# A change to a kernel

A Trainium2 kernel in raw Bass for eight cores. Each change is traced through the code before it is run; then its result is given, and at the end why.

## The inputs

From the reference program:

~~~python
D_MODEL = 1024
BATCH = 8
SEQ = 8192
DEPTH = 2
DEC_BATCH = 32
DEC_SEQ = 64
PAST_LEN = 4096
CHUNK = 64
MLP_CHUNK = 128
HEAD_DIM = 64
D_A = 512
N_HEADS_A = D_A // HEAD_DIM
D_B = 256
POOL_WINDOWS = (2, 4, 8, 16)
N_POOL_GROUPS = len(POOL_WINDOWS)
POOL_GROUP_DIM = D_B // N_POOL_GROUPS
POOL_STATE = max(POOL_WINDOWS) - 1
D_C = 256
N_HEADS_C = D_C // HEAD_DIM
CONV_W = 3
D_MIX = D_A + D_B + D_C
D_IN = 2 * D_A + D_B + 3 * D_C
D_FF = -(-8 * D_MODEL // (3 * 256)) * 256
ALPHA = (2 * DEPTH) ** 0.25
BETA = (8 * DEPTH) ** -0.25
LN_EPS = 1e-5
kernel_name = 'hybrid_stream_gmlp_pool_shortconv_step'
def setup_inputs(seed: int = 0) -> dict:
    key = jax.random.key(seed)
    ks = jax.random.split(key, 24)
    f32 = jnp.float32
    nrm = lambda k, shp, sc: jax.random.normal(k, shp, f32) * sc
    return {
        'x_prompt': nrm(ks[0], (BATCH, SEQ, D_MODEL), 1.0),
        'x_sample': nrm(ks[1], (DEC_BATCH, DEC_SEQ, D_MODEL), 1.0),
        'state_pool': nrm(ks[2], (DEPTH, DEC_BATCH, POOL_STATE, D_B), 1.0),
        'state_conv': nrm(ks[3], (DEPTH, DEC_BATCH, CONV_W - 1, D_C), 1.0),
        'ln_mix_g': 1.0 + nrm(ks[4], (DEPTH, D_MODEL), 0.02),
        'ln_mix_b': nrm(ks[5], (DEPTH, D_MODEL), 0.02),
        'w_in': nrm(ks[6], (DEPTH, D_MODEL, D_IN), D_MODEL ** -0.5),
        'v_norm_g': 1.0 + nrm(ks[7], (DEPTH, D_A), 0.02),
        'v_norm_b': nrm(ks[8], (DEPTH, D_A), 0.02),
        'w_spatial': nrm(ks[9], (DEPTH, N_HEADS_A, MLP_CHUNK, MLP_CHUNK), MLP_CHUNK ** -0.5),
        'b_spatial': 1.0 + nrm(ks[10], (DEPTH, N_HEADS_A, MLP_CHUNK), 0.02),
        'w_pool': nrm(ks[11], (DEPTH, N_POOL_GROUPS, POOL_GROUP_DIM, POOL_GROUP_DIM), POOL_GROUP_DIM ** -0.5),
        'pool_scale': 1.0 + nrm(ks[12], (DEPTH, D_B), 0.1),
        'conv_w': nrm(ks[13], (DEPTH, CONV_W, D_C), CONV_W ** -0.5),
        'w_out': nrm(ks[14], (DEPTH, D_MIX, D_MODEL), BETA * D_MIX ** -0.5),
        'ln_ffn_g': 1.0 + nrm(ks[15], (DEPTH, D_MODEL), 0.02),
        'ln_ffn_b': nrm(ks[16], (DEPTH, D_MODEL), 0.02),
        'w_gate': nrm(ks[17], (DEPTH, D_MODEL, D_FF), D_MODEL ** -0.5),
        'w_up': nrm(ks[18], (DEPTH, D_MODEL, D_FF), D_MODEL ** -0.5),
        'w_down': nrm(ks[19], (DEPTH, D_FF, D_MODEL), BETA * D_FF ** -0.5),
    }
~~~

## The kernel

This version passes the check below. Parts that the changes do not touch are left out, as marked.

~~~python
import collections
import contextlib
import numpy as np
import concourse.bass as bass
import concourse.mybir as mybir
from concourse.bass_utils import run_bass_kernel_spmd
F32 = mybir.dt.float32
BF16 = mybir.dt.bfloat16
F16 = mybir.dt.float16
AF = mybir.ActivationFunctionType
ALU = mybir.AluOpType
D = 1024
DFF = 2816
NK = 8
# ... lines 15 to 36 left out
class Sched:
# ... lines 38 to 44 left out
    def add(self, eng, fn, reads=(), writes=(), dma_chan=None):
        op = _Op(eng, fn, dma_chan is not None, dma_chan)
        op.idx = self.n
        self.n += 1
        deps = {}
        res = self.res
        def dep(o, raw):
            if (not o.is_dma) and (not op.is_dma) and o.eng == op.eng and op.eng == "pe":
                return
            deps[o.idx] = o
        for k in reads:
            st = res.get(k)
            if st is None:
                st = res[k] = [{}, {}]
            for o in st[0].values():
                dep(o, True)
        for k in writes:
            st = res.get(k)
            if st is None:
                st = res[k] = [{}, {}]
            for o in st[1].values():
                dep(o, False)
            for o in st[0].values():
                dep(o, False)
        tok = ("dma", dma_chan) if op.is_dma else eng
        for k in reads:
            res[k][1][tok] = op
        for k in writes:
            st = res[k]
            if st[1]:
                st[0] = {tok: op}
                st[1] = {}
            else:
                st[0][tok] = op
        op.deps = list(deps.values())
        if op.is_dma:
            c = self.chan_count.get(dma_chan, 0) + 1
            self.chan_count[dma_chan] = c
            op.sig = c
        self.ops[eng].append(op)
        return op
    def _plan_waits(self):
# ... lines 87 to 89 left out
        for op in allops:
            Ke = K[op.eng]
            need = {}
            for d in op.deps:
# ... lines 94 to 98 left out
                if cur is None or cur[0] < val:
# ... lines 100 to 125 left out
    def emit(self, final_wait_eng="sp"):
# ... lines 127 to 139 left out
        chans = sorted(self.chan_count.keys(), key=str)
        with contextlib.ExitStack() as st:
            esem = {e: st.enter_context(nc.semaphore("s_" + e)) for e in self.ENGS}
            csem = {}
            for i, c in enumerate(chans):
# ... lines 145 to 170 left out
class Bg:
# ... lines 172 to 175 left out
    def add(self, task):
        self.tasks.append(task)
    def _step(self):
        task = self.tasks[0]
        kind, cost, fn = task.steps.pop(0)
        if fn is not None:
# ... lines 182 to 209 left out
class Ring:
    def __init__(self, seq, slots, issue):
        self.seq, self.issue = seq, issue
        self.free = collections.deque(slots)
# ... lines 214 to 216 left out
    def fill(self):
# ... lines 218 to 222 left out
        if self.heir is not None and self.at == len(self.seq):
# ... lines 224 to 256 left out
class View:
    def __init__(self, group, which, after):
        self.group, self.which, self.after = group, which, after
# ... lines 260 to 262 left out
    def done(self):
        g = self.group
        low = min(g.at)
        if self.after is not None:
            self.after(g.ring.live[g.at[self.which] - low])
# ... lines 268 to 272 left out
        self.ring, self.at = ring, [0] * n
def shared_views(ring, n, after):
    g = Group(ring, n)
    return [View(g, i, after[i] if i < len(after) else None) for i in range(n)]
class Slot:
    def __init__(self, ap, keys, name, lasting):
        self.ap, self.keys, self.name, self.lasting = ap, keys, name, lasting
def build(npt):
    nc = bass.Bass("TRN2", target_bir_lowering=False)
    def din(name, shape):
        return nc.dram_tensor(name, shape, F32, kind="ExternalInput").ap()
    def dout(name, shape):
        return nc.dram_tensor(name, shape, F32, kind="ExternalOutput").ap()
    xp = din("xp", [npt, 128, NK, 512])
    xs = din("xs", [128, NK, 256])
    spool = din("spool", [2, 128, 2, 60])
    sconv = din("sconv", [2, 128, 2, 8])
    pvec = din("pvec", [128, 2 * P_LAYER])
    vrow = din("vrow", [2, 2, 512])
    wpk = din("wpk", [2, NUNIT, 128, 2048])
    wst = din("wst", [2, 128, 8, 128])
    bsp = din("bsp", [2, 2, 4, 128])
    wpl = din("wpl", [2, 64, 4, 64])
    cst = din("cst", [128, 34])
    yp = dout("yp", [npt, 128, NK, 512])
    ys = dout("ys", [128, NK, 256])
    o_pool_p = dout("o_pool_p", [2, 128, 2, 15])
    o_pool_s = dout("o_pool_s", [2, 128, 2, 60])
    o_conv_p = dout("o_conv_p", [2, 128, 2, 2])
# ... lines 302 to 308 stand in the diff
    xsreg = sb("xsreg", [128, 6144], BF16)
    big = sb("big", [128, 22528], BF16)
    xrA = sb("xrA", [128, NK, 512], F32)
    xrB = sb("xrB", [128, NK, 512], F32)
    xtA = sb("xtA", [128, NK, 512], BF16)
    xtB = sb("xtB", [128, NK, 512], BF16)
    vn = sb("vn", [128, 4, 512], BF16)
    xbuf = sb("xbuf", [128, 2, 528], F32)
    zscr = sb("zscr", [128, 2, 528], F32)
    zbuf = sb("zbuf", [128, 2, 516], F32)
    ybuf = sb("ybuf", [128, 2, 512], F32)
    cat = sb("cat", [128, NK, 512], BF16)
    sscr = sb("sscr", [128, 2, 512], F32)
    S1b = sb("S1", [128, 2, 512], F32)
    S2b = sb("S2", [128, 2, 512], F32)
    sq = sb("sq", [128, 2, 512], F32)
    shl = sb("shl", [128, 4, 512], BF16)
    mu = sb("mu", [128, 512], F32)
    rsd = sb("rsd", [128, 512], F32)
    wsT0 = sb("wsT0", [128, 16, 128], BF16)
    bmat0 = sb("bmat0", [128, 8, 128], F32)
    ones = sb("ones", [128, 128], BF16)
    cst_sb = sb("cst_sb", [128, 34], F32)
    pv = sb("pv", [128, 2 * P_LAYER], F32)
    av = sb("av", [128, 2 * P_LAYER], F32)
    a0 = sb("a0", [128, 2], F32)
    epst = sb("epst", [128, 1], F32)
    cbp = sb("cbp", [128, 3, 8], F32)
    cbh = sb("cbh", [128, 2, 4], BF16)
# ... lines 338 to 352 left out
    xrS = xsreg[:, 0:4096].bitcast(F32).rearrange("p (d t) -> p d t", d=NK)
    xtS = xsreg[:, 4096:6144].rearrange("p (d t) -> p d t", d=NK)
# ... lines 355 to 359 left out
    catB = big[:, O_CB:O_CB + 4096].rearrange("p (k t) -> p k t", k=NK)
# ... lines 361 to 371 left out
    S = Sched(nc)
    bg = Bg()
    st = {"pr": 0, "ln": None, "par": 0, "sc": 0, "tb": 0, "sg": 0, "s1": None, "late": None, "xs": None, "s3": None, "gu": None, "owner": [None, None]}
    held_banks = set()
    bank_age = list(range(8))
    def alloc1():
        b = next(b for b in bank_age if b not in held_banks)
        bank_age.remove(b)
        bank_age.append(b)
        return b
    def let_go(b):
        held_banks.discard(b)
        bank_age.remove(b)
        bank_age.append(b)
    def PS(b):
        return ("ps", b)
    class Tile:
        def __init__(self, kind, t, xr, xt, name):
            self.kind, self.t, self.xr, self.xt, self.name = kind, t, xr, xt, name
            self.T = 256 if kind == "s" else 512
            self.nch = self.T // 128
            self.xin = xs if kind == "s" else xp[t]
            self.yout = ys if kind == "s" else yp[t]
            self.task = None
            self.cat = catB if name == "B" and t == 1 else cat
        def CT(self, k):
            return G(O_CB + k * 512, O_CB + (k + 1) * 512) if self.cat is catB else [("cat", k)]
        def XR(self, d):
            return ("xr", self.name, d)
        def XT(self, k):
            return ("xt", self.name, k)
# ... lines 403 to 411 stand in the diff
    gcat = [cat[:, i:i + 2, :].rearrange("p a b -> p (a b)").bitcast(F32).rearrange("p (n c) -> p n c", n=2) for i in (4, 6)]
    gvn = [vn[:, i:i + 2, :].rearrange("p a b -> p (a b)").bitcast(F32).rearrange("p (n c) -> p n c", n=2) for i in (0, 2)]
    GCK = [[("cat", i), ("cat", i + 1)] for i in (4, 6)]
    GVK = [[("vn", i), ("vn", i + 1)] for i in (0, 2)]
    def pdma(fn, reads=(), writes=(), eng="sp"):
        st["pr"] += 1
        return S.add(eng, fn, reads=list(reads), writes=list(writes), dma_chan=("pr", st["pr"]))
    slots = [Slot(ring[:, i, :], [("ring", i)], i, True) for i in range(10)]
    start_slot = Slot(big[:, 15360:17408], G(15360, 17408), "e", False)
    late_slots = [Slot(xsreg[:, 0:2048], [SM.XR(d) for d in range(4)], 10, True),
                  Slot(xsreg[:, 2048:4096], [SM.XR(d) for d in range(4, 8)], 11, True),
                  Slot(xsreg[:, 4096:6144], [SM.XT(d) for d in range(8)], 12, True)]
    out_slots = [Slot(big[:, i * 2048:(i + 1) * 2048], G(i * 2048, (i + 1) * 2048), "o%d" % i, False) for i in range(4)]
    def cast_load(unit, slot):
        l, ui = unit
        S.add("pool", lambda e: e.dma_start(out=slot.ap, in_=wpk[l, ui]), writes=slot.keys, dma_chan=("cw", slot.name))
    def write_back(unit, slot):
        l, ui = unit
        S.add("sp", lambda e: e.dma_start(out=wbf[l, ui, :, 0:2048], in_=slot.ap), reads=slot.keys,
              writes=[("wbf", l, ui)], dma_chan=("wb", slot.name))
    def ring_load(unit, slot):
        kind, l, ui = unit
        if kind == "m":
            S.add("sp", lambda e: e.dma_start(out=slot.ap, in_=wbf[l, ui, :, 0:2048]), reads=[("wbf", l, ui)], writes=slot.keys,
                  dma_chan=("w", slot.name))
        elif kind == "g":
            pr, q = ui
            a, b = 2 * q, min(2 * q + 2, 7)
            S.add("sp", lambda e: e.dma_start(out=slot.ap[:, 0:(b - a) * 1024].rearrange("p (q c) -> p q c", c=1024), in_=wgu[l, pr, :, a:b, :]),
                  reads=[("wgu", l, pr, x, n) for x in range(a, b) for n in range(2)], writes=slot.keys, dma_chan=("w", slot.name))
        else:
            a, b = 16 * ui, min(16 * ui + 16, NDN)
            S.add("sp", lambda e: e.dma_start(out=slot.ap[:, 0:(b - a) * 128], in_=wdn[l, :, a * 128:b * 128]),
                  reads=[("wdn", l, q) for q in range(a, b)], writes=slot.keys, dma_chan=("w", slot.name))
# ... lines 446 to 448 left out
    def prep(unit, slot):
# ... lines 450 to 458 left out
        sub(H[2], Q[1], Q[0], tk, slot.keys)
        sub(H[0], Q[3], H[2], tk, slot.keys + tk)
        sub(H[1], Q[3], Q[1], tk, slot.keys)
        sub(H[3], Q[2], H[0], tk, slot.keys + tk)
        runs = []
        for i, (n, k) in enumerate(c4):
# ... lines 465 to 468 left out
        for r, (n, k0, i0, cnt) in enumerate(runs):
            c0 = (n % 2) * 1408 + k0 * 128
            for part, (p0, p1), src, rk in (("t", (1, 4), raw[:, 0:1536].rearrange("p (q c) -> p q c", q=3), tk),
                                            ("u", (5, 6), raw[:, 1536:2048].rearrange("p (q c) -> p q c", q=1), tk),
                                            ("b", (4, 7), slot.ap[:, 1024:2048].rearrange("p (q c) -> p q c", q=2), slot.keys),
                                            ("a", (0, 1), slot.ap[:, 0:512].rearrange("p (q c) -> p q c", q=1), slot.keys)):
# ... lines 475 to 482 left out
    def prep_pair(unit, slot):
        l, ui = unit
        pr, n = divmod(ui - U_GU - PAIR0, 2)
# ... lines 486 to 491 left out
        sub(H[2], Q[2], Q[0], slot.keys)
        sub(H[0], Q[3], H[2], slot.keys + tk)
        sub(H[1], Q[3], Q[2], slot.keys)
        sub(H[3], Q[1], H[0], slot.keys + tk)
        quads = slot.ap.rearrange("p (q c) -> p q c", q=4)
        rows = raw.rearrange("p (q c) -> p q c", q=4)
        for part, (p0, p1, step), src, rk in (("t", (1, 4, 1), rows[:, 0:3, :], tk), ("u", (5, 6, 1), rows[:, 3:4, :], tk),
                                              ("b", (4, 7, 2), quads[:, 1::2, :], slot.keys), ("a", (0, 1, 1), quads[:, 0:1, :], slot.keys)):
            ch = ("pt", buf, part, 0) if part in "tu" else ("pb", slot.name, part, 0)
            S.add("sp", lambda e, src=src, p0=p0, p1=p1, step=step: e.dma_start(
                out=wgu[l, pr, :, p0:p1:step, n * 512:(n + 1) * 512], in_=src), reads=rk,
                writes=[("wgu", l, pr, p, n) for p in range(p0, p1, step)], dma_chan=ch)
    def paired(ui):
        return U_GU + PAIR0 <= ui < U_GU + PAIR0 + GP
# ... lines 506 to 513 left out
    def load_xt(tl, ks=range(0, NK, 2)):
        for k in ks:
            S.add("pool", lambda e, k=k: e.dma_start(out=tl.xt[:, k:k + 2, :], in_=tl.xin[:, k:k + 2, :]),
                  writes=[tl.XT(k), tl.XT(k + 1)], dma_chan=("xt", tl.name, k))
    def load_xr(tl, after=()):
        for k in range(0, NK, 2):
            S.add("sp", lambda e, k=k: e.dma_start(out=tl.xr[:, k:k + 2, :], in_=tl.xin[:, k:k + 2, :]),
                  reads=list(after), writes=[tl.XR(k), tl.XR(k + 1)], dma_chan=("xr", tl.name, k))
# ... lines 522 to 536 left out
    sring = Ring(s_seq, slots + [start_slot], cast_load)
    order = steady_order(npt, GP)
    seq, plan = [], []
    def take(units):
        at = len(seq)
        seq.extend(units)
        return list(range(at, len(seq)))
    def dn_units(l, p):
        return [("d", l, j) for j in range(-(-22 * p // 16), -(-22 * (p + 1) // 16))]
    def pair_units(l, ps=range(GP // 2)):
        return [("g", l, (p, q)) for p in ps for q in range(4)]
    for o in order:
        l = o[2]
        if o[0] == "in":
            plan.append([take(("m", l, u) for u in range(U_V0, U_OUT))])
        elif o[0] == "out":
            plan.append([take(("m", l, u) for u in range(U_OUT, U_GU))])
        elif o[0] == "gu":
            plan.append([take(pair_units(l) if o[3] == 0 else [("m", l, U_GU + f) for f in GU_ORDER[o[3]:o[4]]])])
        else:
            pd, pg = [], []
            for p in range(14):
                pd += take(dn_units(l, p))
                if o[3] is not None:
                    pg += take(pair_units(o[3][1], [j for j, g in enumerate(DN_GAPS) if g == p]))
            plan.append([pd, pg])
    mring = Pool(seq, ring_load)
    def load_wst(l):
        S.add("pool", lambda e: e.dma_start(out=wsT0[:, 8 * l:8 * l + 8, :], in_=wst[l]), writes=[("wsT", l)], dma_chan=("ws", l, 0))
    def load_wst1(l):
        for gg in range(2):
# ... lines 568 to 598 stand in the diff
        pdma(lambda e, gg=gg: e.dma_start(out=ybuf[gg * 64:(gg + 1) * 64, 0, :].rearrange("p (a b) -> p a b", a=4)[:, :, gg * 64:(gg + 1) * 64],
                                          in_=wpl[gg]), reads=[("ybuf", 0)], writes=[("wpl", gg)])
    def load_state(l):
        S.add("sp", lambda e: e.dma_start(out=stin[:], in_=spool[l]), writes=["stin"], dma_chan="si1")
        S.add("sp", lambda e: e.dma_start(out=stin2[:], in_=sconv[l]), writes=["stin2"], dma_chan="si2")
        for i in range(2):
            S.add("sp", lambda e, i=i: e.dma_start(out=sscr[:, i, :], in_=vrow[l, i:i + 1, :].broadcast_to([128, 512])),
                  writes=[("sscr", i)], dma_chan=("svr", i))
    def load_bm(l):
        for hh in range(2):
            pr = slice(hh * 64, (hh + 1) * 64)
            pdma(lambda e, hh=hh, pr=pr: e.dma_start(
                out=bmat0[pr, 4 * l:4 * l + 4, :], in_=bsp[l, hh].unsqueeze(0).broadcast_to([64, 4, 128])), writes=[("bm0", l, hh)])
            for half in range(2):
                pdma(lambda e, hh=hh, pr=pr, half=half: e.dma_start(
# ... lines 614 to 624 stand in the diff
        S.add("dve", lambda e, li=li, sc=sc: e.tensor_scalar(out=wpT[:, li, :], in0=ybuf[:, 0, li * 128:(li + 1) * 128], scalar1=sc, scalar2=None,
                                                             op0=ALU.mult), reads=["pv", ("ybuf", 0), ("wpl", 0), ("wpl", 1)], writes=K_WP)
    def bias_sums():
        for i, c in enumerate((8, P_GF + 8, P_LAYER + 8)):
            av8 = av[:, c:c + 8]
            S.add("dve", lambda e, i=i, a=av8: e.tensor_tensor(out=cbp[:, i, 0:4], in0=a[:, 0:4], in1=a[:, 4:8], op=ALU.add), reads=["av"], writes=["cbp"])
        for w in (2, 1):
            S.add("dve", lambda e, w=w: e.tensor_tensor(out=cbp[:, :, 0:w], in0=cbp[:, :, 0:w], in1=cbp[:, :, w:2 * w], op=ALU.add), reads=["cbp"], writes=["cbp"])
        S.add("dve", lambda e: e.tensor_copy(out=cbh[:, 0, 0:3], in_=cbp[:, :, 0]), reads=["cbp"], writes=["cbh"])
        S.add("dve", lambda e: e.tensor_tensor(out=cbh[:, 1, 0:3], in0=cbp[:, :, 0], in1=cbh[:, 0, 0:3], op=ALU.subtract), reads=["cbp", "cbh"], writes=["cbh"])
    def bias_totals():
        b = alloc1()
        for q in range(2):
            S.add("pe", lambda e, q=q: e.matmul(ps[:, b, 0:3], lhsT=ones[:], rhs=cbh[:, q, 0:3], start=(q == 0), stop=(q == 1)),
                  reads=["ones", "cbh"], writes=[PS(b)])
        S.add("act", lambda e: e.activation(out=cb[:, 0:3], in_=ps[:, b, 0:3], func=AF.Copy, scale=1.0 / D), reads=[PS(b)], writes=["cb"])
    def bias_total(which, l):
        if which == "mix" and l == 0:
            return a0[:, 1:2], "a0"
        i = 2 * l if which == "ffn" else 1
        return cb[:, i:i + 1], "cb"
    def bm_of(l, var):
        return (bmat1 if var else bmat0), (K_BM1 if var else [("bm", l, 0)])
    def bm_loads(l, var):
        return [("bm1", l, hh, half) for hh in range(2) for half in range(2)] if var else [("bm0", l, hh) for hh in range(2)]
    def clear_ws(l):
        S.add("dve", lambda e: e.memset(wsT0[64:128, 8 * l:8 * l + 8, 0:64], 0.0), writes=WS(l, 0))
    def fold_v_bias(l, var):
# ... lines 653 to 671 left out
    def accx(tl, which, l, d, src, rk, lo=0, hi=None):
        ag, _, key = residual(which, l)
        xr = tl.xr[:, d, lo:tl.T if hi is None else hi]
        S.add("dve", lambda e: e.scalar_tensor_tensor(out=xr, in0=xr, scalar=ag(d), in1=src, op0=ALU.mult, op1=ALU.add),
              reads=rk + [tl.XR(d), key], writes=[tl.XR(d)])
    def flush(only=None):
        if st["late"] is not None and (only is None or st["late"] is only):
            st["late"]()
            st["late"] = None
    def stats(tl, which, l, d, first):
        T = tl.T
        _, ab, key = residual(which, l)
        xr = tl.xr[:, d, 0:T]
        par = st["par"]
        S1, S2, k1, k2 = S1b[:, par, 0:T], S2b[:, par, 0:T], ("S1", par), ("S2", par)
        if first:
            owner = st["owner"][par]
            if owner is not None:
# ... lines 690 to 693 left out
        S.add("act", lambda e: e.activation(out=o2, in_=xr, func=AF.Square, bias=ab(d)), reads=[tl.XR(d), key], writes=[ko])
        flush()
        if first:
            st["s1"] = (xr, tl.XR(d))
        else:
            other, ok = st["s1"] or (S1, k1)
            st["s1"] = None
            S.add("pool", lambda e: e.tensor_tensor(out=S1, in0=other, in1=xr, op=ALU.add), reads=[tl.XR(d), ok], writes=[k1])
# ... lines 702 to 705 left out
    def ln_task(tl, which, l):
        T = tl.T
# ... lines 708 to 715 left out
        def split(i):
            src, sk = (S1b[:, par, 0:T], ("S1", par)) if i == 0 else (S2b[:, par, 0:T], ("S2", par))
            def f():
                S.add("act", lambda e: e.copy(out=shl[:, 2 * i, 0:T], in_=src), reads=[sk], writes=[("shl", 2 * i)])
# ... lines 720 to 735 left out
        def norm(d):
            xr = tl.xr[:, d, 0:T]
            g = pv[:, g0 + d:g0 + d + 1]
            b_ = pv[:, g0 + 8 + d:g0 + 8 + d + 1]
            def f():
                S.add("dve", lambda e: e.scalar_tensor_tensor(out=xr, in0=xr, scalar=ab(d), in1=mu[:, 0:T], op0=ALU.add, op1=ALU.subtract),
                      reads=[tl.XR(d), key, "mu"], writes=[tl.XR(d)])
                S.add("dve", lambda e: e.tensor_tensor(out=xr, in0=xr, in1=rsd[:, 0:T], op=ALU.mult), reads=[tl.XR(d), "rsd"], writes=[tl.XR(d)])
                if final:
                    S.add("act", lambda e: e.activation(out=xr, in_=xr, func=AF.Identity, scale=g, bias=b_), reads=[tl.XR(d), "pv"], writes=[tl.XR(d)])
                    if d % 2:
                        S.add("sp", lambda e: e.dma_start(out=tl.yout[:, d - 1:d + 1, :], in_=tl.xr[:, d - 1:d + 1, 0:T]),
                              reads=[tl.XR(d - 1), tl.XR(d)], dma_chan=("xr", tl.name, d - 1))
                else:
                    S.add("act", lambda e: e.activation(out=tl.xt[:, d, 0:T], in_=xr, func=AF.Identity, scale=g, bias=b_),
                          reads=[tl.XR(d), "pv"], writes=[tl.XT(d)])
# ... lines 752 to 755 left out
        steps += [("d", 1.35, norm(d)) for d in range(NK)]
        if final and tl.kind == "p" and tl.t + 2 < npt:
            steps += [("t", 4.0 if tl.t else 9.0, None), ("d", 0.0, lambda: load_xr(P[tl.t + 2]))]
# ... lines 759 to 764 left out
    def stage_in(tl, l, W):
        sample = tl.kind == "s"
        T, nch = tl.T, tl.nch
# ... lines 768 to 781 left out
        def v_part(c, kc):
            u, b = u0 if kc < 4 else u1, vb[c]
            S.add("pe", lambda e: e.matmul(
                ps[:, b, :], lhsT=tl.xt[:, kc, c * 128:(c + 1) * 128], rhs=u.ap[:, (kc % 4) * 512:(kc % 4 + 1) * 512],
                start=(kc == 0), stop=(kc == 7)), reads=[tl.XT(kc)] + u.keys, writes=[PS(b)])
        for kc in range(6):
            for c in range(nch):
                v_part(c, kc)
            if kc % 2:
                yield 0.43 * nch, 0.0
        for c in range(nch):
# ... lines 793 to 797 left out
            yield 0.43, 0.9
        W.done()
        W.done()
        if tl is P[0] and l == 0:
# ... lines 802 to 825 left out
        if sample:
            for j in range(2):
                S.add("act", lambda e, j=j: e.copy(out=xbuf[:, j, 0:LP].rearrange("p (s q) -> p s q", s=4)[:, :, 0:15],
                                                   in_=stin[:, j, :].rearrange("p (s q) -> p s q", s=4)), reads=["stin"], writes=[("xbuf", j)])
                S.add("act", lambda e, j=j: e.copy(out=zbuf[:, j, 0:LC].rearrange("p (s q) -> p s q", s=4)[:, :, 0:2],
                                                   in_=stin2[:, j, :].rearrange("p (s q) -> p s q", s=4)), reads=["stin2"], writes=[("zbuf", j)])
        else:
            S.add("act", lambda e: e.copy(out=xbuf[:, :, 0:15], in_=ptail[:, l, :, :]), reads=["ptail%d" % l], writes=[("xbuf", 0), ("xbuf", 1)])
            S.add("act", lambda e: e.copy(out=zbuf[:, :, 0:2], in_=ctail[:, l, :, :]), reads=["ctail%d" % l], writes=[("zbuf", 0), ("zbuf", 1)])
        def fm_group(j):
            u = W.unit(0)
            b = alloc1()
            for kc in range(NK):
                S.add("pe", lambda e, kc=kc, b=b, w=u.ap: e.matmul(ps[:, b, 0:T], lhsT=w[:, kc * 256 + j * 128:kc * 256 + (j + 1) * 128],
                                                                   rhs=tl.xt[:, kc, 0:T], start=(kc == 0), stop=(kc == 7)),
                      reads=[tl.XT(kc)] + u.keys, writes=[PS(b)])
            return b
        dt = 1.73 * T / 512
        A, B = zscr[:, 0, :], zscr[:, 1, :]
        AK, BK = ("zscr", 0), ("zscr", 1)
        LO, HI, ALL = slice(0, 64), slice(64, 128), slice(0, 128)
        def pool_sums(j):
            X, XK = xbuf[:, j, :], ("xbuf", j)
            def add(o, ok, i, ik, at, sh, pr=ALL):
                S.add("pool", lambda e: e.tensor_tensor(out=o[pr, at:LP], in0=i[pr, at:LP], in1=i[pr, at - sh:LP - sh], op=ALU.add),
                      reads=[ik], writes=[ok])
            add(A, AK, X, XK, 1, 1)
            if j == 0:
                add(B, BK, A, AK, 3, 2, HI)
            else:
                add(B, BK, A, AK, 3, 2)
                add(A, AK, B, BK, 7, 4)
                add(B, BK, A, AK, 15, 8, HI)
        def pool_diff(j):
            X, XK = xbuf[:, j, :], ("xbuf", j)
            for pr, src, sk in ((LO, A, AK), (HI, B, BK)):
# ... lines 862 to 871 left out
        for j in range(2):
            b = fm_group(j)
            S.add("act", lambda e, j=j, b=b: e.copy(out=xb_valid(j), in_=seg(ps[:, b, 0:T])), reads=[PS(b)], writes=[("xbuf", j)])
            yield dt, 0.0
        pool_sums(0)
        W.done()
        if sample:
            for j in range(2):
                S.add("act", lambda e, j=j: e.copy(out=sto[:, j, :].rearrange("p (s q) -> p s q", s=4), in_=xb_valid(j)[:, :, 49:64]),
                      reads=[("xbuf", j)], writes=["sto"])
            S.add("sp", lambda e: e.dma_start(out=o_pool_s[l], in_=sto[:]), reads=["sto"], dma_chan="so1")
        else:
            S.add("act", lambda e: e.copy(out=ptail[:, l, :, :], in_=xbuf[:, :, T:T + 15]), reads=[("xbuf", 0), ("xbuf", 1)], writes=["ptail%d" % l])
            if tl.t == npt - 1:
                S.add("sp", lambda e: e.dma_start(out=o_pool_p[l], in_=ptail[:, l, :, :]), reads=["ptail%d" % l], dma_chan="so3")
        for j in range(2):
            b = fm_group(j)
            S.add("act", lambda e, j=j, b=b: e.copy(out=z_valid(j), in_=seg(ps[:, b, 0:T])), reads=[PS(b)], writes=[("zbuf", j)])
            yield dt, 0.0
# ... lines 891 to 897 left out
        for j in range(2):
# ... lines 899 to 910 left out
            yield dt, 2.2 if j == 0 else 2.5
        W.done()
        if sample:
            for j in range(2):
                S.add("act", lambda e, j=j: e.copy(out=sto2[:, j, :].rearrange("p (s q) -> p s q", s=4), in_=z_valid(j)[:, :, 62:64]),
                      reads=[("zbuf", j)], writes=["sto2"])
            S.add("sp", lambda e: e.dma_start(out=o_conv_s[l], in_=sto2[:]), reads=["sto2"], dma_chan="so2")
        else:
            S.add("act", lambda e: e.copy(out=ctail[:, l, :, :], in_=zbuf[:, :, T:T + 2]), reads=[("zbuf", 0), ("zbuf", 1)], writes=["ctail%d" % l])
            if tl.t == npt - 1:
                S.add("sp", lambda e: e.dma_start(out=o_conv_p[l], in_=ctail[:, l, :, :]), reads=["ctail%d" % l], dma_chan="so4")
        for j in range(2):
# ... lines 923 to 929 left out
            yield dt, 2.3
        W.done()
        if tl is P[0] and l == 0:
            fold_v_bias(0, 0)
        bm, bk = bm_of(l, var)
        for j in range(4):
# ... lines 936 to 953 left out
            yield 2.1 * T / 512, 1.4
    def after_acc(tl, which, l):
        tl.task = st["owner"][st["par"]] = ln_task(tl, which, l)
        bg.add(tl.task)
        st["par"] ^= 1
    def pool_fold(l, i):
        s = out_slots[i]
        b = alloc1()
        for dd in range(2):
            for kk in range(2):
                c0 = dd * 1024 + (4 + kk) * 128
                S.add("pe", lambda e, dd=dd, kk=kk, c0=c0, b=b: e.matmul(
                    ps[:, b, (2 * dd + kk) * 128:(2 * dd + kk + 1) * 128], lhsT=wpT[:, 2 * l + kk, :], rhs=s.ap[:, c0:c0 + 128], start=True, stop=True),
                    reads=K_WP + s.keys, writes=[PS(b)])
        S.add("act", lambda e: e.copy(out=s.ap.rearrange("p (a c) -> p a c", a=2)[:, :, 512:768], in_=ps[:, b, :].rearrange("p (a c) -> p a c", a=2)),
              reads=[PS(b)], writes=s.keys)
        write_back((l, U_OUT + i), s)
    def stage_out(tl, l, W, fold=False):
        T = tl.T
        KO = (6, 7, 4, 5, 0, 1, 2, 3)
        if fold:
            pool_fold(l, 0)
        for d in range(NK):
            if fold and d % 2 == 0 and d < 6:
                pool_fold(l, d // 2 + 1)
            u = W.unit(0)
            b = alloc1()
            for i, k in enumerate(KO):
                S.add("pe", lambda e, d=d, k=k, i=i, b=b, w=u.ap: e.matmul(
                    ps[:, b, 0:T], lhsT=w[:, (d % 2) * 1024 + k * 128:(d % 2) * 1024 + (k + 1) * 128],
                    rhs=tl.cat[:, k, 0:T], start=(i == 0), stop=(i == 7)), reads=tl.CT(k) + u.keys, writes=[PS(b)])
            if d % 2:
                W.done()
            acc(tl, "mix", l, d, b, d == 0)
            yield 1.73 * T / 512, 1.4 * T / 512
        after_acc(tl, "mix", l)
    def gu_block(tl, u, hv, hk):
        T = tl.T
        bb = []
        for wi in range(2):
            b = alloc1()
            bb.append(b)
            for kc in range(NK):
                S.add("pe", lambda e, kc=kc, b=b, wi=wi: e.matmul(ps[:, b, 0:T], lhsT=u.ap[:, wi * 1024 + kc * 128:wi * 1024 + (kc + 1) * 128],
                                                                  rhs=tl.xt[:, kc, 0:T], start=(kc == 0), stop=(kc == 7)),
                      reads=[tl.XT(kc)] + u.keys, writes=[PS(b)])
            if wi == 0:
# ... lines 1001 to 1003 left out
                yield 1.73 * T / 512, 0.0
        S.add("dve", lambda e: e.tensor_tensor(out=hv, in0=sscr[:, i, 0:T], in1=ps[:, bb[1], 0:T], op=ALU.mult),
              reads=[PS(bb[1]), ("sscr", i)], writes=hk)
    def x_sums(tl):
        lo, hi = slice(0, 256), slice(256, 512)
        A = lambda h, t: tl.xt[:, 4 * h:4 * h + 4, t]
        XKS = [tl.XT(k) for k in range(NK)]
        sm = lambda s: xsum[s // 2][:, s % 2]
        for o, a, b, op, rk in ((0, A(0, hi), A(1, hi), ALU.add, []), (1, sm(0), A(0, lo), ALU.subtract, XSK[0]),
                                (2, A(0, lo), A(0, hi), ALU.subtract, []), (3, A(1, lo), sm(1), ALU.subtract, XSK[0])):
            S.add("dve", lambda e, o=o, a=a, b=b, op=op: e.tensor_tensor(out=sm(o), in0=a, in1=b, op=op),
                  reads=XKS + rk, writes=XSK[o // 2])
    def gu_pair(tl, W, pr):
        lo, hi = slice(0, 256), slice(256, 512)
        f0 = PAIR0 + 2 * pr
        xv = lambda h, t: (lambda k: tl.xt[:, 4 * h + k, t], lambda k: [tl.XT(4 * h + k)])
# ... lines 1020 to 1027 left out
        prods = (("1", "A", xv(0, lo), False, True), ("6", "B", sv(1), True, True), ("7", "C", sv(2), True, True),
                 ("5", "D", sv(0), True, True), ("2", "A", xv(1, lo), False, False), ("4", "C", xv(1, hi), True, False),
                 ("3", "D", sv(3), False, False))
        for pos, (nm, bn, (rhs, rk), t16, fresh) in enumerate(prods):
# ... lines 1032 to 1038 left out
            for n in range(2):
                for k in range(4):
# ... lines 1041 to 1043 left out
                    S.add("pe", lambda e, n=n, w=w, r=rhs(k), b=b, go=(fresh and n == 0 and k == 0), end=(k == 3): e.matmul(
                        ps[:, b, n * 256:(n + 1) * 256], lhsT=w, rhs=r, start=go, stop=end, skip_group_check=True),
                        reads=rk(k) + u.keys, writes=[PS(b)])
            if pos % 2 or pos == 6:
                W.done()
            cost = 0.7
            if nm == "1":
                S.add("act", lambda e, b=b: e.copy(out=s0, in_=v2(b)), reads=[PS(b)], writes=K0)
                cost = 0.0
            elif nm == "6":
                tt(u2, s0, v2(b), K0 + [PS(b)], K2)
            elif nm == "7":
                tt(s0, u2, v2(b), K2 + [PS(b)], K0)
            elif nm == "5":
                tt(v0, s0, v2(b), K0 + [PS(b)], KV0)
            elif nm == "2":
                S.add("act", lambda e, b=b: e.activation(out=sscr[:, 0, :], in_=ps[:, b, :], func=AF.Silu), reads=[PS(b)], writes=[("sscr", 0)])
                cost = 0.0
            elif nm == "4":
                tt(v1, u2, v2(b), K2 + [PS(b)], KV1)
                S.add("act", lambda e: e.activation(out=s2[1], in_=v1, func=AF.Silu), reads=KV1, writes=[("sscr", 1)])
            else:
                tt(u2, u2, v2(b), K2 + [PS(b)], K2)
                tt(hid[:, f0:f0 + 2, lo], s2[0], u2, [("sscr", 0)] + K2, hk, ALU.mult)
                tt(hid[:, f0:f0 + 2, hi], s2[1], v0, [("sscr", 1)] + KV0, hk, ALU.mult)
                cost = 2.1
            yield 0.87, cost
    def half_sums(k0, k1):
        lo, hi = slice(0, 256), slice(256, 512)
        A = lambda h, t: hid[:, 11 * h + k0:11 * h + k1, t]
        HKS = HK(k0, k1) + HK(11 + k0, 11 + k1)
        sm = lambda s: ssum[:, s, k0:k1, :]
        for o, a, b, op in ((0, A(0, hi), A(1, hi), ALU.add), (1, sm(0), A(0, lo), ALU.subtract),
# ... lines 1077 to 1083 stand in the diff
            x_sums(tl)
# ... lines 1085 to 1091 stand in the diff
            yield y
            if n == 8:
                first_sums()
    def stage_gu(tl, l, W, f0, f1):
        if f0 == 0:
            ready(tl, l)
            for pr in range(GP // 2):
                yield from gu_pair(tl, W, pr)
            return
        late = st["xs"] != (tl.t, l)
        if late:
            bg.finish(tl.task)
        st["gu"] = (tl.t, l)
# ... lines 1105 to 1111 stand in the diff
            if i in SUMS_AT:
                half_sums(*SUMS_AT[i])
            yield 1.73, 2.5 if i in SUMS_AT else 0.7
        if f1 == NFC and l == 1 and tl.t + 2 < npt:
            load_xt(P[tl.t + 2])
    def stage_dn(tl, l, W):
        lo, hi = slice(0, 256), slice(256, 512)
        h16 = lambda s: (lambda k: ssum[:, s, k, :], lambda k: SK(s, k, k + 1))
        hb = lambda h, t: (lambda k: hid[:, 11 * h + k, t], lambda k: HK(11 * h + k, 11 * h + k + 1))
        tv = yflat.rearrange("p (n t c) -> p n t c", n=2, t=2)
        TK = [("ybuf", 0), ("ybuf", 1)]
        base = [0]
        heads = [alloc1(), alloc1()]
        held_banks.update(heads)
        v2 = lambda b: ps[:, b, :].rearrange("p (n c) -> p n c", n=2)
        s0, u2 = [cat[:, i:i + 2, :].rearrange("p a b -> p (a b)").bitcast(F32).rearrange("p (n c) -> p n c", n=2) for i in (0, 2)]
        SK0, SK1 = [("cat", 0), ("cat", 1)], [("cat", 2), ("cat", 3)]
        yy = zscr[:, 0, 0:512].rearrange("p (n c) -> p n c", n=2)
        def tt(out, a, b, r, w):
            S.add("dve", lambda e: e.tensor_tensor(out=out, in0=a, in1=b, op=ALU.add), reads=r, writes=w)
        def product(np_, pi, b, operand, t16, fresh):
            rhs, rk = operand
            for nn in range(2):
                for k in range(11):
                    q = dn_at(np_, pi, nn, k)
                    u = W.unit(q // 16 - base[0])
                    w = u.ap[:, (q % 16) * 128:(q % 16 + 1) * 128]
                    w = w.bitcast(F16) if t16 else w
                    S.add("pe", lambda e, nn=nn, w=w, r=rhs(k), go=(fresh and nn == 0 and k == 0), end=(k == 10): e.matmul(
                        ps[:, b, nn * 256:(nn + 1) * 256], lhsT=w, rhs=r, start=go, stop=end, skip_group_check=True),
                        reads=rk(k) + u.keys, writes=[PS(b)])
# ... lines 1143 to 1145 left out
        for np_ in range(2):
            product(np_, 0, heads[np_], hb(0, lo), False, True)
            yield 2.42, 1.0
        for np_ in range(2):
            bA = heads[np_]
            bank = {"A": bA}
            S.add("act", lambda e, o=s0, a=v2(bA): e.copy(out=o, in_=a), reads=[PS(bA)], writes=SK0)
            prods = (("6", "B", h16(1), True, True), ("7", "C", h16(2), True, True), ("5", "D", h16(0), True, True),
                     ("2", "A", hb(1, lo), False, False), ("4", "C", hb(1, hi), True, False), ("3", "D", h16(3), False, False))
            for pi, (nm, bn, operand, t16, fresh) in enumerate(prods):
# ... lines 1156 to 1187 left out
                yield 2.42, cost
# ... lines 1189 to 1192 left out
    def dn_plain(ti, l, gi, W):
        tl = TRIO[ti]
        T, ks = tl.T, DN_GROUPS[gi]
        m = len(ks)
        base = 0
        for n in range(4):
            for half in range(2):
                d = n + 4 * half
                b = alloc1()
                for i in range(m):
                    ci = n * m + i
                    u = W.unit(ci // 4 - base)
                    for kh in range(2):
                        c0 = (2 * kh + half) * 512 + (ci % 4) * 128
                        hv, hk = hid3(ti, 2 * i + kh)
                        S.add("pe", lambda e, b=b, w=u.ap[:, c0:c0 + 128], hv=hv, go=(i == 0 and kh == 0), end=(i == m - 1 and kh == 1): e.matmul(
                            ps[:, b, 0:T], lhsT=w, rhs=hv, start=go, stop=end), reads=hk + u.keys, writes=[PS(b)])
                if gi == 0:
                    accx(tl, "ffn", l, d, ps[:, b, 0:T], [PS(b)])
                else:
                    xr = tl.xr[:, d, 0:T]
                    S.add("dve", lambda e, xr=xr, b=b: e.tensor_tensor(out=xr, in0=xr, in1=ps[:, b, 0:T], op=ALU.add),
                          reads=[tl.XR(d), PS(b)], writes=[tl.XR(d)])
                    stats(tl, "ffn", l, d, d == 0)
                yield 0.43 * m * T / 512, (1.4 if gi else 0.75) * T / 512
            while 4 * (base + 1) <= (n + 1) * m:
                W.done()
                base += 1
        if gi:
            after_acc(tl, "ffn", l)
    class Outs:
        def __init__(self):
            self.at = 0
        def unit(self, i):
            return out_slots[self.at + i]
        def done(self):
            self.at += 1
    def startup(l):
        A, B, C = range(3)
        def gu(ti, i, first):
            if first:
                bg.finish(TRIO[ti].task)
            h = TRIO[ti].T / 512
            yield from gu_block(TRIO[ti], views[ti].unit(0), *hid3(ti, i))
            views[ti].done()
            yield 1.73 * h, 0.7 * h
        def mixer(ti):
            if l == 1:
                bg.finish(TRIO[ti].task)
# ... lines 1242 to 1255 stand in the diff
        for i in range(12 + 8):
            if i == 2:
                yield from stage_out(SM, l, Outs())
                if l == 0:
                    clear_ws(1)
                    bias_totals()
            for ti, lag in ((A, 0), (B, 6), (C, 8)):
                if 0 <= i - lag < 12:
                    yield from gu(ti, i - lag, i == lag)
        for ti in range(3):
            yield from dn_plain(ti, l, 0, views[ti])
            if l == 0 and ti < 2:
                fold_v_bias(1, ti)
        for i in range(10):
            yield from gu(A, i, False)
            if i >= 5:
                yield from gu(B, i - 5, False)
                yield from gu(C, i - 5, False)
        if l == 1 and npt > 2:
            load_xt(P[2])
        yield from dn_plain(A, l, 1, views[A])
        for i in range(5, 10):
            yield from gu(B, i, False)
            yield from gu(C, i, False)
        if l == 1 and npt > 3:
            load_xt(P[3])
        if l == 1:
            for at in range(2):
                yield from stage(at)
        yield from dn_plain(B, l, 1, views[B])
        yield from dn_plain(C, l, 1, views[C])
        if l == 0:
            for i in range(4):
                cast_load((1, U_OUT + i), out_slots[i])
    def stage(at):
        o, units = order[at], [Taker(mring, u) for u in plan[at]]
        stg, who, l = o[:3]
        tl = P[who]
        if stg == "in":
            if l == 1:
                bg.finish(tl.task)
            return with_sums(stage_in(tl, l, units[0]))
        if stg == "out":
            return stage_out(tl, l, units[0])
        if stg == "gu":
            return stage_gu(tl, l, units[0], *o[3:])
        return stage_mix(stage_dn(tl, l, units[0]), (P[o[3][0]], o[3][1]) if o[3] else None,
                         stage_gu(P[o[3][0]], o[3][1], units[1], 0, GP) if o[3] else None)
# ... lines 1304 to 1310 stand in the diff
                    yield next(gu)
    def run(g):
        for pe_us, dve_us in g:
            bg.advance(pe_us, dve_us)
    sring.heir = mring
    views = shared_views(sring, 3, (prep_unit, write_unit))
    run(startup(0))
    run(startup(1))
    for at in range(2, len(order)):
        run(stage(at))
    while bg.tasks:
        bg.finish(bg.tasks[0])
    with nc.allow_non_contiguous_dma(reason="small parameter and state transfers"):
        S.emit(final_wait_eng="sp")
    return nc
def steady_order(npt, gp):
    items = [[], []]
    for t in range(2, npt):
        for l in range(2):
            items[t % 2].append((t, l))
    out = []
    prev = None
    cover = gp + 8
    for x in (y for pair in zip(*items) for y in pair):
        out.append(("in",) + x)
        if prev:
            out.append(("gu",) + prev + (cover, cover + 1))
        out.append(("out",) + x)
        if prev:
# ... lines 1340 to 1360 left out
def _pack_weights(w_in, w_out, w_gate, w_up, w_down):
    out = np.empty((2, NUNIT, 128, 2048), np.float32)
    for l in range(2):
# ... lines 1364 to 1375 left out
        for u in range(11):
            for i, (n, k) in enumerate(combos[4 * u:4 * u + 4]):
# ... lines 1378 to 1427 left out
~~~

## The check

Each version is built for the chip and then run in the instruction-level simulator with its race detector on. The run must end, and the outputs must be finite and agree with the reference within bounds. A version can fail by a data race, a semaphore race, a deadlock, NaN or inf, wrong values, a read of memory that it has not written, or a refusal by the build. The simulator fills memory that was never written with NaN and refuses most reads of bytes that still belong to an earlier tile. The race detector takes semaphore waits and drains, with what follows from them, as order. Queue order serves between TensorE's matmuls and transposes, except in the row-tile case below; on another engine it does not order a compute instruction's write after an earlier compute instruction's read, whatever the distance. It also counts as data races, when nothing orders them, two engines on one PSUM bank and 32-partition quadrant, reads included; two matmuls from different row tiles of one tiling mode into one bank and quadrant; and two Pool instructions in which different Q7 cores both read or both write the same 16 partitions, the cores being counted from each operand's start partition. A wait on an engine's compute instruction covers its earlier compute instructions. Most reads of SBUF or PSUM bytes last written under another tensor's name are refused, padding included.

## Change 1, to the kernel above

~~~diff
--- before.py
+++ after.py
@@ -302,7 +302,7 @@
     o_conv_s = dout("o_conv_s", [2, 128, 2, 8])
     o_v = dout("o_v", [2, 256, 512])
     wbf = nc.dram_tensor("wbf", [2, U_DN, 128, WROW], BF16).ap()
-    wgu = nc.dram_tensor("wgu", [2, 4, 128, 7, 1024], BF16).ap()
+    wgu = nc.dram_tensor("wgu", [2, 5, 128, 7, 1024], BF16).ap()
     wdn = nc.dram_tensor("wdn", [2, 128, DNROW], BF16).ap()
     sb = nc.alloc_sbuf_tensor
     ring = sb("ring", [128, 10, 2048], BF16)
@@ -403,9 +403,9 @@
     P = [Tile("p", t, (xrA, xrB)[t % 2], (xtA, xtB)[t % 2], "AB"[t % 2]) for t in range(npt)]
     SM = Tile("s", 0, xrS, xtS, "S")
     TRIO = (P[0], P[1], SM)
-    DN_GAPS = (9, 9, 10, 11)
+    DN_GAPS = (10, 10, 10, 11, 11)
     GP = 2 * len(DN_GAPS)
-    PAIR0 = 3
+    PAIR0 = 1
     GU_ORDER = list(range(PAIR0, PAIR0 + GP)) + list(range(PAIR0)) + list(range(PAIR0 + GP, NFC))
     xsum = [b[:].rearrange("p a b -> p (a b)").bitcast(F16)[:, 0:2048].rearrange("p (s k t) -> p s k t", s=2, k=4) for b in (xbuf, zbuf)]
     XSK = [[("xbuf", 0), ("xbuf", 1)], [("zbuf", 0), ("zbuf", 1)]]
@@ -568,31 +568,27 @@
             S.add("pool", lambda e, gg=gg: e.dma_start(
                 out=wsT1[gg * 64:(gg + 1) * 64, 8 * l:8 * l + 8, gg * 64:(gg + 1) * 64], in_=wst[l, 0:64, :, 0:64]),
                 reads=K_WS1, writes=[("ws1", l, gg)], dma_chan=("ws", l, 1 + gg))
-    load_xt(P[0], (0,))
     sring_slots = sring.free
     first = [sring_slots.popleft() for _ in range(2)]
     sring_slots.extendleft(reversed(first))
     hold = collections.deque(list(sring_slots)[1:])
     sring.free = collections.deque([sring_slots[0]])
     sring.fill()
-    load_xt(P[0], (2, 4))
     sring.free = collections.deque([hold.popleft()])
     sring.fill()
-    load_xt(P[0], (6,))
     sring.free = collections.deque([hold.popleft() for _ in range(2)])
     sring.fill()
     load_wst(0)
     sring.free = collections.deque([hold.popleft() for _ in range(4)])
     sring.fill()
-    load_xt(P[1])
     for i in range(4):
         cast_load((0, U_OUT + i), out_slots[i])
     load_wst1(0)
-    load_xt(SM)
     sring.free = hold
     sring.fill()
     load_wst(1)
     load_wst1(1)
+    load_xr(P[0])
     pdma(lambda e: e.dma_start(out=pv[:], in_=pvec), writes=["pv"])
     pdma(lambda e: e.dma_start(out=cst_sb[:], in_=cst), writes=["cst"])
     for gg in range(2):
@@ -614,11 +610,20 @@
                     out=bmat1[pr, 4 * l:4 * l + 4, half * 64:(half + 1) * 64],
                     in_=bsp[l, hh][:, 0:64].unsqueeze(0).broadcast_to([64, 4, 64])), writes=[("bm1", l, hh, half)])
     load_bm(0)
-    load_xr(P[0], after=slots[6].keys)
+    load_xr(P[1], after=slots[4].keys)
     load_state(0)
-    load_xr(P[1], after=out_slots[3].keys)
-    load_xr(SM, after=out_slots[3].keys)
+    load_xr(SM, after=out_slots[1].keys)
     load_bm(1)
+    def make_xt(tl, k):
+        S.add("act", lambda e: e.copy(out=tl.xt[:, k:k + 2, :], in_=tl.xr[:, k:k + 2, 0:tl.T]),
+              reads=[tl.XR(k), tl.XR(k + 1)], writes=[tl.XT(k), tl.XT(k + 1)])
+    def making_xt(g, n0, tl):
+        for n, y in enumerate(g):
+            yield y
+            if n0 <= n < n0 + 4:
+                make_xt(tl, 2 * (n - n0))
+    for k in range(0, NK, 2):
+        make_xt(P[0], k)
     S.add("dve", lambda e: e.tensor_scalar(out=av[:], in0=pv[:], scalar1=ALPHA, scalar2=None, op0=ALU.mult), reads=["pv"], writes=["av"])
     for li in range(4):
         sc = pv[:, (li // 2) * P_LAYER + P_PS + li % 2:(li // 2) * P_LAYER + P_PS + li % 2 + 1]
@@ -1077,7 +1082,7 @@
                             (2, A(0, lo), A(0, hi), ALU.subtract), (3, A(1, lo), sm(1), ALU.subtract)):
             S.add("dve", lambda e, o=o, a=a, b=b, op=op: e.tensor_tensor(out=sm(o), in0=a, in1=b, op=op),
                   reads=HKS + (SK(o - 1, k0, k1) if o in (1, 3) and o != 3 else SK(1, k0, k1) if o == 3 else []), writes=SK(o, k0, k1))
-    SUMS_AT = {17: (3, 6), 19: (6, 9), 20: (9, 10), 21: (10, 11)}
+    SUMS_AT = {20: (7, 10), 21: (10, 11)}
     def ready(tl, l):
         if st["xs"] != (tl.t, l):
             bg.finish(tl.task)
@@ -1085,7 +1090,8 @@
             st["xs"] = (tl.t, l)
     def first_sums():
         if st["s3"] != st["gu"]:
-            half_sums(0, 3)
+            half_sums(0, 4)
+            half_sums(4, 7)
             st["s3"] = st["gu"]
     def with_sums(g):
         for n, y in enumerate(g):
@@ -1105,7 +1111,7 @@
         for n, i in enumerate(GU_ORDER[f0:f1]):
             if late and n == 5:
                 ready(tl, l)
-            if i == 17:
+            if i == 18:
                 first_sums()
             yield from gu_block(tl, W.unit(0), hid[:, i, :], HK(i, i + 1))
             W.done()
@@ -1242,14 +1248,14 @@
             yield from stage_in(TRIO[ti], l, views[ti])
         if l == 1:
             load_state(1)
-        yield from mixer(A)
+        yield from making_xt(mixer(A), 15, P[1]) if l == 0 else mixer(A)
         if l == 0:
             bias_sums()
         if l == 1:
             yield from stage_out(P[0], l, Outs(), fold=True)
         yield from mixer(B)
         if l == 0:
-            yield from stage_out(P[0], l, Outs(), fold=True)
+            yield from making_xt(stage_out(P[0], l, Outs(), fold=True), 3, SM)
             fold_v_bias(0, 1)
         yield from mixer(C)
         yield from stage_out(P[1], l, Outs())
@@ -1304,7 +1310,7 @@
     def stage_mix(dn, nxt, gu):
         for p, y in enumerate(dn):
             yield y
-            if nxt is not None and p == DN_GAPS[0] - 4:
+            if nxt is not None and p == DN_GAPS[0] - 2:
                 ready(*nxt)
             if nxt is not None:
                 for _ in range(7 * DN_GAPS.count(p)):
~~~

### Trace

Step 1. Inventory of the hunks.
- `wgu`: second dimension grows from 4 to 5, in DRAM.
- `DN_GAPS` has five entries, so `GP` = 10. `PAIR0` = 1, and `GU_ORDER` = 1..10, 0, 11..21.
- Start-up: the initial `load_xt` of P[0], P[1] and SM is gone. `load_xr(P[0])` moves ahead of `pv`.
- `load_xr(P[1])` is gated by slot 4 and `load_xr(SM)` by out slot 1. `make_xt` and `making_xt` are new, and P[0]'s four copies are emitted there.
- `SUMS_AT`, `first_sums` and the `i == 18` trigger: `ssum` and `hid` ranges.
- `startup`: `making_xt` wraps mixer(A) from yield 15 for P[1], and the l == 0 `stage_out(P[0])` from yield 3 for SM.
- `stage_mix`: `ready` is called at p == 8 (10 − 2) instead of 5 (9 − 4).

Step 2. Bounds of `wgu`. `divmod(ui - U_GU - PAIR0, 2)` runs over 0..9, so pr is 0..4 and n is 0..1. Five groups hold that. Reader `pair_units` uses `range(GP // 2)` = 0..4, with q 0..3 and a..b covering 0..7. Keys `("wgu", l, pr, x, n)` match the writer's parts: 0 from "a", 1..3 from "t", 4 and 6 from "b", 5 from "u". All seven parts are written for both n.

Step 3. Do pair writes to `hid` destroy what `stage_dn` still reads? `f0 = PAIR0 + 2 * pr` gives 1, 3, 5, 7, 9, so columns 1..10 are written. `stage_dn` yields 2 + 12 = 14 times. `hb(0, lo)` reads 0..10 only at p = 0 and 1. Later products read `ssum` or `hb(1, ..)`, columns 11..21. The first pair is pulled after p = 10, so columns 1..10 are dead by then. Column 11 would collide, but the last one written is 10.

Step 4. Generator and ring counts. At p = 10, `7 * 3` = 21 pulls; at p = 11, 14 more; 35 in all. `gu_pair` yields 7 times and there are 5 pairs, so 35 yields exist and no `next` runs dry. The plan puts 12 "g" units behind dn units up to p = 10. Index 22·11 = 242 leaves dn unit 15 partly used and held. Thirteen lasting slots leave 12 for the others, and each pair releases its four units at positions 1, 3, 5 and 6. No cycle appears in the printed part; the `Pool` class itself is left out.

Step 5. Banks. At p = 10 and 11 the dn side has part of its A, B, C, D set in use and `gu_pair` has up to four more. The earlier gaps already included both p values, and pairs run one after another. The simultaneous demand is therefore the one formerly met at p = 10 and 11. The hold and release lines are left out.

Step 6. Half sums. `half_sums(k0, k1)` needs `hid` k0..k1−1 and 11+k0..11+k1−1. `first_sums` now needs 0..6 and 11..17. Positions in `GU_ORDER`: 0 at 10, 11 at 11, 17 at 17, 18 at 18. Cover is `gp + 8` = 18, so the unit after "in" is i = 18. The part before it ends at 17. `i == 18` fires before block 18, with 17 written. `SUMS_AT[20]` needs 7..9 and 18..20, called after block 20. `SUMS_AT[21]` needs 10 and 21. The ranges 0–4, 4–7, 7–10, 10–11 cover all 11 columns once.

Step 7. `first_sums` now needs paired columns 1..6, which formerly it did not (0..2 and 11..13). Are the pairs always emitted before `with_sums` reaches n == 8? Pair products read `xsum`, which aliases `xbuf` and `zbuf`. The next `stage_in` overwrites those buffers before n == 8, at its state or tail copy. So any order correct for the pairs places them before that "in". Lines 1340 to 1360 are left out, but this dependency bounds them. For order[0], `st["s3"]` and `st["gu"]` are both None, so nothing is summed too early.

Step 8. `ready` at p == 8 calls `x_sums`; the first pair comes after p == 10. Both sums tensors are written before their first PE read, and `XSK` keys carry the order. Moving it later creates no missing producer.

Step 9. P[0]'s `xt`. `load_xr(P[0])` writes XR(0..7) and each `make_xt` reads XR(k), XR(k+1) and writes XT(k), XT(k+1). Four calls cover eight chunks. ACT reads fp32 SBUF and writes bf16 SBUF, which is legal. The values equal the former casting load's, since residual `xr` is not altered before `stage_out`.

Step 10. P[1]'s `xt`. Does mixer(A) yield far enough? Printed yields in `stage_in`: 3 (kc odd, six chunks), 4 (c loop), 2 (pool), 2 (z), 2, 2, then 4 in the last loop, 19 in all, n = 0..18. `n0 = 15` gives n = 15, 16, 17, 18, so chunks 0, 2, 4, 6. The copy for n = 18 runs when the consumer resumes the generator, before it is exhausted. Any extra yields in left-out lines only add to n. P[1].xr is untouched until `stage_out(P[1])`, so the copied data is raw input.

Step 11. SM's `xt`. `stage_out` yields 8 times; n = 3..6 makes all four copies. `tl.xr[:, k:k + 2, 0:256]` fits `xrS`. mixer(C), the first reader of SM.xt, comes later. The late ring slots over `xsreg` are tracked by SM.XR and SM.XT.

Step 12. Can SP block? `load_xr(P[1])` depends on the cast load of slot 4, already issued on Pool in the third refill group. `load_xr(SM)` depends on out slot 1's cast load, also issued earlier. Neither needs a later SP action visible here. The gating reads also make the next writer of those slots wait, through `st[1]`. Each `("xr", name, k)` channel keeps one initial load before its later use. Channels for SM's `xt` vanish, so the semaphore count does not grow.

Step 13. New timing of pair preparation. Formerly the first paired unit was 3; now unit 1 is prepared when view A finishes i = 2, after `stage_out(SM)` at i == 2. Does `raw`/`tk` alias a buffer that still holds live data? If so, that data would be overwritten in program order, a finite wrong value that no wait catches. Lines 486 to 491, which name the scratch, are left out. Buffers dead by then, such as `vn` or `xbuf`, are equally possible. This stays open and cannot be counted as a finding.

Step 14. Precision. Two more feed-forward chunks per tile use the fp16 sum scheme already used by eight. The added error is of the same kind and modest.

Step 15. Weighing. No printed line yields a fault. The riskiest new access is the pair write to `hid[:, f0:f0 + 2]` beside the dn reads, closed by `hb(1, ..)` reading only columns 11..21 once p exceeds 1. The remaining doubt is the hidden scratch of `prep_pair`, which would show as wrong values. The forecast is a pass.

Verdict before the run: it passes the check (chance of passing: 75 in 100).

### Result

The version passed the check. It also gave the right result on a Trainium2 chip.

## Why change 1 passed

A near version read memory that it had not written, or went out of bounds:

~~~text
RuntimeError: Attempt to read data for sbuf tensor xtB (id: 12) accessed memory that's uninitialized
~~~

From that version to this one:

~~~diff
--- before.py
+++ after.py
@@ -1249,5 +1249,5 @@
         if l == 1:
             load_state(1)
-        yield from making_xt(mixer(A), 17, P[1]) if l == 0 else mixer(A)
+        yield from making_xt(mixer(A), 15, P[1]) if l == 0 else mixer(A)
         if l == 0:
             bias_sums()
~~~

The removed `load_xt(P[1])` used to fill all of `xtB`. Now `making_xt` writes two chunks after each of four yields, and only while the wrapped generator still yields. `mixer(A)` runs `stage_in`, whose printed yields are 3 + 4 + 2 + 2 + 2 + 2 + 4 = 19, so n is 0 to 18. With `n0` = 15 the test `n0 <= n < n0 + 4` holds at 15, 16, 17 and 18, giving `make_xt` k = 0, 2, 4, 6: all eight chunks, with no yield to spare.

The near version differs only in `making_xt(mixer(A), 17, P[1])`. It matches n = 17 and 18 alone, so chunks 0 to 3 are written and 4 to 7 never are. The message names `xtB` as uninitialized. The reader is likely the `v_part` matmul of `mixer(B)` at `kc` 4; the message does not name it. No dependency key can help, since an absent writer leaves nothing to wait on. The count comes from the code, the refusal from the message.

The source is sound: `load_xr(P[1])` fills `xrB`, `make_xt` reads it under `tl.XR(k)`, and `stage_out(P[1])` changes it only after `mixer(B)`. For SM, `stage_out` yields 8 times, so n = 3 to 6 fits.

The trace in hindsight. The forecast was right. Step 10 decided it: it counted 19 yields and placed the four copies at n = 15 to 18, which is the margin that the near version oversteps. Step 15 ranked the pair write to `hid` as riskiest, but step 10 holds the access that a near run shows to break. Step 13 rested on left-out lines for the scratch of `prep_pair`; the pass shows no harm from preparing unit 1 in this version. Steps 4 and 5 leaned on the unprinted `Pool` class and bank-release lines, and step 7 on the unprinted rest of `steady_order`; the pass settles these for the simulator, and the chip run gave the right result. Step 14's modest added error also stayed within bounds.

To carry over. When a bulk load is replaced by copies hooked to the yields of a generator, count that generator's yields and check that the last hooked index exists, so that every chunk is written before its first reader.
